# A change to a kernel

A Trainium2 kernel in raw Bass. Each change is traced through the code before it is run; then its result is given, and at the end why.

## The inputs

From the reference program:

~~~python
D_MODEL = 1024
BATCH = 1
SEQ = 256
DEPTH = 1
CTX_LEN = 256
GRID_W = 64
EPS = 1e-6
HG_HEADS = 4
HG_DK = 128
HG_DV = 128
HG_KDIM = HG_HEADS * HG_DK
HG_WIDTH = HG_HEADS * HG_DV
CHUNK = 32
HY_WIDTH = 512
HY_SHORT = 3
HY_EMB = 33
HY_FILTER_HIDDEN = 64
HY_FILTER_SCALE = 0.05
HY_DECAY_TARGET = 1e-2
HY_FAST_PCT = 0.3
HY_SLOW_PCT = 1.5
SPLIT_POINTS = (HG_KDIM, 2 * HG_KDIM, 3 * HG_KDIM, 3 * HG_KDIM + HG_WIDTH,
                3 * HG_KDIM + 2 * HG_WIDTH, 3 * HG_KDIM + 2 * HG_WIDTH + 3 * HY_WIDTH)
IN_WIDTH = 3 * HG_KDIM + 2 * HG_WIDTH + 3 * HY_WIDTH + 2 * D_MODEL
N_GROUPS = 4
EXPERTS_PER_GROUP = 8
TOP_K = 2
D_EXPERT = 512
F32 = jnp.float32
DEPTH_2 = 2
N_EVEN = (DEPTH_2 + 1) // 2
N_ODD = DEPTH_2 // 2
M_HEADS = 4
M_HEAD_DIM = D_MODEL // M_HEADS
M_WIDTH = M_HEADS * M_HEAD_DIM
M_CHUNK = 128
M_CONV = 3
P_WINDOWS = (2, 4, 8, 16)
P_GROUPS = len(P_WINDOWS)
P_GROUP_DIM = D_MODEL // P_GROUPS
P_WIDTH = P_GROUPS * P_GROUP_DIM
N_GATE = 4 * M_HEADS
def setup_inputs(seed=0):
    out = dict(first_inputs(seed))
    for name, value in second_inputs(seed + 1).items():
        if name != "x":
            out[name + "_2"] = value
    return out
def setup_inputs(seed=0):
    import zlib
    import numpy as np
    out = dict(_drawn_inputs(seed))
    spreads = {}
    factors = {'ctx': 7.865,
     'c_ctx': 8.0,
     'ada_b': 2.954,
     'norm1_g': 3.154,
     'hgrn_lb': 4.976,
     'hgrn_norm_g': 6.464,
     'hy_conv_b': 8.0,
     'hy_filt_b1': 3.851,
     'hy_filt_freq1': 5.291,
     'hy_filt_freq2': 6.272,
     'moe_router_g_b': 8.0,
     'moe_router_e_b': 4.723,
     'b_mod_2': 2.702,
     'g_pre_2': 3.625,
     'g_post_2': 6.809,
     'ab_mnorm_2': 8.0,
     'ab_pool_scale_2': 8.0,
     'c_sink_2': 64.0}
    for name, (base, spread) in spreads.items():
        noise = np.random.default_rng([zlib.crc32(name.encode()), seed]).standard_normal(out[name].shape)
        drawn = base * np.exp(spread * noise) if base else spread * noise
        out[name] = __import__('jax').numpy.asarray(drawn.astype(out[name].dtype))
    for name, factor in factors.items():
        out[name] = (out[name] * factor).astype(out[name].dtype)
    return out
~~~

## The kernel

This version passes the check below. Parts that the changes do not touch are left out, as marked.

~~~python
from contextlib import ExitStack
import numpy as np
import concourse.bass as bass
from concourse import mybir
F32 = mybir.dt.float32
I32 = mybir.dt.int32
ALU = mybir.AluOpType
ACT = mybir.ActivationFunctionType
AXX = mybir.AxisListType.X
P = 128
D = 1024
DT = D // P
T = 256
TT = T // P
T2 = 2 * T
EPS = 1e-6
BIG = 1e30
H1, DK, CHUNK = 4, 128, 32
NCH = T // CHUNK
# ... lines 20 to 26 stand in the diff
AH, AKV, AD = 16, 4, 64
# ... lines 28 to 34 stand in the diff
    COL[_n] = (_at, _w)
    _at += _w
NVEC = _at
def shape_constants():
    c = {}
    t = np.arange(T)
    quarter = D // 4
    omega = (1.0 / (10000.0 ** (np.arange(quarter, dtype=np.float32) / np.float32(quarter)))).astype(np.float32)
    def axis_emb(pos):
        a = pos.astype(np.float32)[:, None] * omega[None, :]
        return np.concatenate([np.sin(a), np.cos(a)], -1)
    pos = np.concatenate([axis_emb(t // 64), axis_emb(t % 64)], -1).astype(np.float32)
# ... lines 47 to 79 left out
    same = s // CHUNK == q // CHUNK
# ... lines 81 to 83 left out
    c["slot_no"] = np.tile(np.arange(CAP), (P, 1))
# ... lines 85 to 103 left out
    return {k: np.ascontiguousarray(v if v.dtype == np.int32 else v.astype(np.float32)) for k, v in c.items()}
def layout(inputs):
# ... lines 106 to 110 left out
    gb, gate_w = np.zeros(P, np.float32), np.zeros((P, DT, P), np.float32)
    off = i["ab_w_in_2"].shape[2] - 4 * MH
    for n, at in enumerate((0, 64, 32, 96)):
        s = slice(n * MH, (n + 1) * MH)
        gb[at:at + MH] = i["ab_b_gate_2"][0, s]
        gate_w[:, :, at:at + MH] = i["ab_w_in_2"][0, :, off:][:, s].reshape(DT, P, MH).transpose(1, 0, 2)
# ... lines 117 to 123 stand in the diff
    a["cvec"] = np.stack([v.reshape(DT, P) for v in (i["c"], i["c_ctx"], i["c_2"], i["c_ctx_2"])]).transpose(2, 1, 0)
    a["x"], a["ctx"], a["ctx_2"] = tokens(i["x"]), tokens(i["ctx"]), tokens(i["ctx_2"])
    a["fcol"] = np.stack([i["hy_filt_b1"][0], i["hy_filt_freq1"][0], i["hy_filt_b2"][0], i["hy_filt_freq2"][0]], 1)
# ... lines 127 to 133 left out
    heads = [8 * m + g + 4 * half for m in range(2) for g in range(4) for half in range(2)]
    order = np.concatenate([np.arange(h * AD, (h + 1) * AD) for h in heads])
    w = a["c_w_in_2"]
    a["c_w_in_2"] = np.concatenate([w[:, order], w[:, D:D + 512], w[:, D + 512:][:, order]], 1)
# ... lines 138 to 152 left out
        self.tensor, self.words, self.at = tensor, words, 0
# ... lines 154 to 156 left out
        self.at = mark
    def take(self, *shape):
        n = int(np.prod(shape))
        n_even = n + n % 2
        assert self.at + n_even <= self.words, (self.at, n_even, self.words)
        flat = self.tensor[:, self.at:self.at + n]
        self.at += n_even
        if len(shape) == 1:
            return flat
        names = "abcdef"[:len(shape)]
        spec = f"p ({' '.join(names)}) -> p {' '.join(names)}"
        return flat.rearrange(spec, **{k: v for k, v in zip(names[1:], shape[1:])})
def bc(ap, shape):
    return ap.broadcast_to(shape)
def build(nc, d, out):
    ctx = ExitStack()
    with ctx:
        def sb(name, shape, dt=F32):
            return ctx.enter_context(nc.sbuf_tensor(name, shape, dt))
        def sem(name):
            return ctx.enter_context(nc.semaphore(name))
        ident = sb("ident", [P, P])
# ... lines 179 to 187 left out
        X = sb("X", [P, DT, T2])
        H = sb("H", [P, DT, T2])
        rstd = sb("rstd", [P, T2])
        ring = sb("ring", [P, RING, SLOT])
# ... lines 192 to 198 left out
        WORK = 33100
        work = sb("work", [P, WORK])
        ar = Arena(work, WORK)
        bank = [ctx.enter_context(nc.psum_tensor(f"bank{i}", [P, 512], F32)) for i in range(8)]
        def vec(name, a=0, b=None):
            at, w = COL[name]
            return vecs[:, at + a:at + (w if b is None else b)]
        slot_filled = [sem(f"slot_filled{i}") for i in range(RING)]
        last_use = {}
        stage_done = sem("stage_done")
# ... lines 209 to 213 left out
        class Chain:
            def __init__(self, eng, s):
                self.eng, self.s, self.n = eng, s, 0
            def link(self, ins):
                self.n += 1
                ins.then_inc(self.s, 1)
                self.eng.wait_ge(self.s, self.n)
        stages = {"pe": 0, "act": 0, "dve": 0}
        def stage_end(eng, who):
            stages[who] += 1
            eng.drain().then_inc(stage_done, 1)
            eng.wait_ge(stage_done, 3 * stages[who])
        chunks = []
        slot_until = [(-RING + s, None) for s in range(RING)]
        slot_turns = [0] * RING
        now = [0]
# ... lines 230 to 243 left out
        for c in range(12):
# ... lines 245 to 248 left out
            in_chunk.append(plan(d["w_in"][c], steps=1, held=7))
            for i in range(hosted):
                mod_chunk.append(plan(mod_src(len(mod_chunk)), steps=2))
            now[0] += 2 * max(0, 4 - hosted)
# ... lines 253 to 256 left out
        moe_slots = sorted(range(RING), key=lambda s: slot_until[s][0])
        before_moe = [slot_until[s][1] for s in moe_slots]
        n_moe = 3 * NG * NE
        AB = (0, 1, 2, 3, 4, 5, 10, 11, 12, 13, 6, 7, 8, 9)
        second = [d["ab_w_in_2"][c] for c in AB] + [d["ab_w_out_2"][r] for r in range(4)]
# ... lines 262 to 268 stand in the diff
        AT_C = AT_SECOND + 18
        AT_CO = AT_C + 5
        def chunk_wait(pe, c):
            _, s, turns, _ = chunks[c]
            pe.wait_ge(slot_filled[s], 16 * turns)
        def slot_k(c, k, a, b):
            return ring[:, chunks[c][1], k * 512 + a:k * 512 + b]
        def slot_w(c, k, a, b):
            return ring[:, chunks[c][1], k * 1024 + a:k * 1024 + b]
        def load_chunk(sp, c):
            src, s, _, displaced = chunks[c]
            if displaced is not None:
                sp.wait_ge(*last_use[displaced])
            sp.dma_start(ring[:, s, :], src).then_inc(slot_filled[s], 16)
# ... lines 283 to 312 left out
        def std_act(act, n):
# ... lines 314 to 316 left out
            nc.scalar.activation(rstd[:, 0:n // 4], bank[NORM_BANK[u]][:, 0:n // 4], ACT.Sqrt, bias=epsc[:], scale=1.0 / D).then_inc(std_done, 1)
# ... lines 318 to 330 left out
        def modulate_dve(dve, both):
            rows = norm_rows_dve(dve)
            for k in range(DT):
                for j in range(1 + both):
                    s = slice(j * T, (j + 1) * T)
                    nc.vector.scalar_tensor_tensor(out=H[:, k, s], in0=X[:, k, s], scalar=coef[:, j, k:k + 1],
                                                   in1=rows[:, s], op0=ALU.mult, op1=ALU.mult).then_inc(scaled, 1)
# ... lines 338 to 371 left out
        def loads_act(act):
# ... lines 373 to 377 left out
            act.dma_start(ident[:], d["ident"]).then_inc(vecs_in, 16)
# ... lines 379 to 398 left out
        def mod_cols_pe(pe, m):
# ... lines 400 to 404 left out
            nc.tensor.transpose(bank[4][:, 0:P], modrow[:, m % 2, :], ident[:]).then_inc(mcol_mm, 1)
        def mod_step_dve(dve, m):
# ... lines 407 to 409 left out
            mod, b, at = (mod1, "ada_b", 4 * m) if m < 12 else (mod2, "bm2", 4 * (m - 12))
            nc.vector.tensor_tensor(mod[:, at:at + 4, :], bank[4][:, 0:P].rearrange("p (g r) -> p g r", r=32)[:, :, 0:2],
                                    bc(vec(b, at, at + 4).unsqueeze(2), [P, 4, 2]), ALU.add).then_inc(mcol_out, 1)
# ... lines 413 to 461 left out
        def mod_dve(dve, chain):
# ... lines 463 to 489 left out
            nc.vector.tensor_tensor(lbt, lbv, bc(lbc.unsqueeze(1), [P, 2, 8]), ALU.subtract).then_inc(lb_e, 1)
# ... lines 491 to 515 left out
        def proj_tile(pe, c, j, rhs, n, last, kt=DT, weight=slot_k):
# ... lines 517 to 525 left out
        def proj_first(pe, c, rhs, n, modulated, extra=None):
# ... lines 527 to 614 left out
        def gla_pe(pe):
# ... lines 616 to 634 left out
            for dr in range(2):
                pe.wait_ge(gq_done, 3 * dr + 2)
                for t in range(TT):
                    for h in range(H1):
                        s = slice(h * T + t * P, h * T + (t + 1) * P)
                        mm = nc.tensor.matmul(bank[n][:, h * P:(h + 1) * P], ge[:, dr, 1, s], ge[:, dr, 0, s], start=True, stop=True,
                                              skip_group_check=True)
# ... lines 642 to 663 left out
            for i in range(NCH):
# ... lines 665 to 676 left out
                for dr in range(2):
                    cidx = i if dr == 0 else NCH - 1 - i
                    for h in range(H1):
                        c0 = (h % 2) * T + cidx * CHUNK
                        mm = nc.tensor.matmul(bank[6 + h // 2][:, c0:c0 + CHUNK], st_all[:, i % 2, dr, h, :],
                                              cum[:, 0, dr, h, cidx * CHUNK:(cidx + 1) * CHUNK], start=False, stop=(i == NCH - 1),
                                              skip_group_check=True)
# ... lines 684 to 690 left out
        def gla_act(act, chain):
# ... lines 692 to 707 left out
            for dr in range(2):
                ins = nc.scalar.copy(st_all[:, 0, dr, :, :].rearrange("p h v -> p (h v)"), bank[4 + dr][:])
            ins.then_inc(st_ready, 1)
# ... lines 711 to 729 left out
        def gla_dve(dve, chain):
# ... lines 731 to 734 left out
            for dr in range(2):
                for h in range(H1):
                    n = dr * H1 + h
                    ins = nc.vector.tensor_scalar(sn[:, :, dr, h, :], sn[:, :, dr, h, :], omlb[:, n:n + 1], None, ALU.mult)
# ... lines 739 to 741 left out
            for dr in range(2):
# ... lines 743 to 746 left out
                nc.vector.tensor_tensor(cu, cu, lf, ALU.subtract).then_inc(dif_done, 1)
# ... lines 748 to 756 left out
            for dr in range(2):
# ... lines 758 to 760 left out
                shape = [P, H1 * NCH, CHUNK]
                nc.vector.tensor_tensor(dif[:, dr, :].rearrange("p (c s) -> p c s", s=CHUNK), b3, bc(b3[:, :, ref:ref + 1], shape),
                                        ALU.subtract).then_inc(dif_done, 1)
                nc.vector.tensor_tensor(ge[:, dr, 2, :].rearrange("p (c s) -> p c s", s=CHUNK), bc(b3[:, :, end:end + 1], shape), b3,
                                        ALU.subtract).then_inc(dif_done, 1)
# ... lines 766 to 787 left out
            for i in range(NCH - 1):
                for dr in range(2):
# ... lines 790 to 794 left out
                    for h in range(H1):
                        ins = nc.vector.scalar_tensor_tensor(out=st_all[:, (i + 1) % 2, dr, h, :], in0=st_all[:, i % 2, dr, h, :],
                                                             scalar=etot[:, dr, h * NCH + cidx:h * NCH + cidx + 1],
                                                             in1=bank[2 * (i % 2) + dr][:, h * P:(h + 1) * P], op0=ALU.mult, op1=ALU.add)
                    ins.then_inc(st_ready, 1)
# ... lines 800 to 856 left out
        def hy_dve(dve, chain):
# ... lines 858 to 867 left out
            for b in range(2):
# ... lines 869 to 872 left out
                nc.vector.tensor_tensor(ys[:, b, :], ys[:, b, :], tmp, ALU.subtract).then_inc(ys_done, 1)
# ... lines 874 to 879 left out
                chain.link(nc.vector.scalar_tensor_tensor(out=ybT[:, j, :], in0=hyu[:, j, :], scalar=vec("hyd", j, j + 1), in1=y, op0=ALU.mult, op1=ALU.add))
# ... lines 881 to 925 left out
        def merge_dve(dve, chain):
            dve.wait_ge(proj_out, 20 + 12 + 16)
            for j in range(DT):
# ... lines 929 to 932 left out
                ins = nc.vector.tensor_tensor(mix[:, j, :], mtmp[:, 0, :], mtmp[:, 1, :], ALU.add)
                ins.then_inc(mix_done, 1)
# ... lines 935 to 938 left out
                                               in1=X[:, j, 0:T], op0=ALU.mult, op1=ALU.add).then_inc(x1_done, 1)
            norm_inv_dve(dve, T)
        ar.to(0)
# ... lines 942 to 948 stand in the diff
        tri = ar.take(P)
        member = ar.take(TT, NX)
        count = ar.take(1)
        lg = ar.take(TT, 36)
# ... lines 953 to 960 stand in the diff
            for t in range(TT):
                for k in range(DT):
                    mm = nc.tensor.matmul(bank[t][:, 0:36], H[:, k, t * P:(t + 1) * P], router_w[:, k, :], start=(k == 0), stop=(k == DT - 1))
                mm.then_inc(rt_mm, 1)
            for t in range(TT):
                for k in range(DT):
                    mm = nc.tensor.transpose(bank[2 + 2 * t + k // 4][:, (k % 4) * P:(k % 4 + 1) * P], H[:, k, t * P:(t + 1) * P], ident[:])
# ... lines 968 to 971 left out
            nc.tensor.matmul(bank[0][:, 0:NX], tri, member[:, 0, :], start=True, stop=True)
            nc.tensor.matmul(bank[0][:, NX:2 * NX], ones[:], member[:, 0, :], start=True, stop=False, skip_group_check=True)
# ... lines 974 to 979 stand in the diff
            act.dma_start(X[:, :, T:T2], d["ctx_2"]).then_inc(ctx2_in, 16)
            modulate_act(act, mod1, 24, False)
# ... lines 982 to 989 left out
        def router_dve(dve, chain):
# ... lines 991 to 1006 left out
            V.tensor_tensor(ex4, g4, bc(r1, s4), ALU.subtract).then_inc(rt_x, 1)
# ... lines 1008 to 1020 left out
            V.tensor_tensor(r3, r1, r3, ALU.subtract).then_inc(rt_x, 1)
            L(V.tensor_tensor(tm8, oh1, oh2, ALU.add))
            for g in range(NG):
                ins = V.tensor_tensor(member[:, :, g * NE:(g + 1) * NE], tm8, bc(oh4[:, :, g:g + 1], s8), ALU.mult)
            ins.then_inc(member_out, 1)
# ... lines 1026 to 1029 left out
            L(V.tensor_tensor(r3, r2, r3, ALU.mult))
            L(V.tensor_tensor(oh1, oh1, bc(r2, s8), ALU.mult))
            L(V.tensor_tensor(oh2, oh2, bc(r3, s8), ALU.mult))
# ... lines 1033 to 1048 stand in the diff
        pick_t = ar.take(TT, P)
        psig = ar.take(512)
# ... lines 1051 to 1059 stand in the diff
        pick_ready, pick_w_ready = sem("pick_ready"), sem("pick_w_ready")
# ... lines 1061 to 1088 stand in the diff
            with pe.If(v == 0):
                sparse_pe(pe)
            with pe.Else():
                dense_pe(pe)
        def moe_act(act, chain):
            v = act.value_load(over[0:1, 0:1], min_val=0, max_val=1)
# ... lines 1095 to 1098 left out
        def moe_dve(dve, chain):
            v = dve.value_load(over[0:1, 0:1], min_val=0, max_val=1)
            with dve.If(v == 0):
                sparse_dve(dve)
# ... lines 1103 to 1236 stand in the diff
        ar.to(m_moe)
        hid = ar.take(2, 4, T)
        sig = ar.take(2, 2, 512)
# ... lines 1240 to 1242 left out
        def dense_sync(sp):
            def put(j, src):
                sp.dma_start(ring[:, moe_slots[j % RING], :], src).then_inc(dense_filled[j % RING], 16)
            put(0, expert_src(wg, 0))
            put(1, expert_src(wu, 0))
            put(2, expert_src(wg, 1))
            sp.wait_ge(gate_mm, 2)
            put(3, expert_src(wd, 0))
            sp.wait_ge(up_mm, 2)
            put(4, expert_src(wu, 1))
            with sp.Fori(2, NX) as e:
                for j, (w, back) in enumerate(((wg, 0), (wd, 1), (wu, 0))):
                    if j == 0:
                        sp.wait_ge(gate_mm, e * 2)
                    elif j == 1:
                        sp.wait_ge(down_mm, e * 4 - 4)
                    else:
                        sp.wait_ge(up_mm, e * 2)
                    put(2 + j, expert_src(w, e - back if back else e))
            sp.wait_ge(gate_mm, 2 * NX)
            put(n_moe - 1, expert_src(wd, NX - 1))
        def dense_pe(pe):
            def filled(j, n):
                pe.wait_ge(dense_filled[j % RING], n)
            def narrow(slot, b0, signal):
                for f in range(4):
# ... lines 1269 to 1271 left out
                    if f % 2:
                        mm.then_inc(signal, 1)
            def down(slot, buf, acc_wait):
                for n in range(4):
                    t, half = n // 2, n % 2
                    acc_wait(n)
                    for f in range(4):
                        mm = nc.tensor.matmul(bank[4 + n][:], hid[:, buf, f, t * P:(t + 1) * P], ring[:, slot, f * 1024 + half * 512:f * 1024 + half * 512 + 512],
                                              start=(f == 0), stop=(f == 3))
                    mm.then_inc(down_mm, 1)
# ... lines 1282 to 1288 left out
            def expert(e, first_time, buf):
# ... lines 1290 to 1294 left out
                down(s[3], 1 - buf, (lambda n: None) if first_time else (lambda n: pe.wait_ge(acc_out, e * 4 + (n + 1 - 8))))
# ... lines 1296 to 1302 left out
            pe.wait_ge(hid_out, 2 * NX)
            down(moe_slots[(n_moe - 1) % RING], (NX - 1) % 2, lambda n: pe.wait_ge(acc_out, 4 * NX + n + 1 - 8))
        def dense_act(act):
            def expert(e, buf, first_time):
                for b in range(2):
                    act.wait_ge(gate_mm, e * 2 + (b + 1))
# ... lines 1309 to 1316 left out
        def dense_dve(dve):
            def hidden(e, buf):
                for b in range(2):
                    dve.wait_ge(silu_out, e * 2 + (b + 1))
                    dve.wait_ge(up_mm, e * 2 + (b + 1))
                    nc.vector.tensor_tensor(hid[:, buf, :, :].rearrange("p f t -> p (f t)")[:, b * 512:(b + 1) * 512], sig[:, buf, b, :],
                                            bank[2 + b][:], ALU.mult).then_inc(hid_out, 1)
            def gather(e, guard):
                for n in range(4):
                    t, half = n // 2, n % 2
                    dve.wait_ge(down_mm, e * 4 + (n + 1))
                    if guard:
                        dve.wait_ge(acc_out, e * 4 + (n + 1 - 4))
                    a = acc[:, t, half * 512:(half + 1) * 512]
                    col = comb[:, t, bass.ds(e, 1)] if not isinstance(e, int) else comb[:, t, e:e + 1]
                    nc.vector.scalar_tensor_tensor(out=a, in0=bank[4 + n][:], scalar=col, in1=a, op0=ALU.mult, op1=ALU.add).then_inc(acc_out, 1)
# ... lines 1333 to 1335 left out
            gather(0, False)
            hidden(1, 1)
            with dve.Fori(1, NX - 1, 2) as e:
                gather(e, True)
                hidden(e + 1, 0)
# ... lines 1341 to 1347 stand in the diff
            for j in range(DT):
                if j >= 4:
                    pe.wait_ge(accT_out, j - 3)
                for t in range(TT):
                    mm = nc.tensor.transpose(bank[j % 4][:, t * P:(t + 1) * P], acc[:, t, j * P:(j + 1) * P], ident[:])
# ... lines 1353 to 1362 left out
        def last1_dve(dve, chain):
# ... lines 1364 to 1368 left out
            rows = norm_rows_dve(dve)
# ... lines 1370 to 1440 left out
        def in2_dve(dve, chain):
# ... lines 1442 to 1450 left out
            for n in range(16):
# ... lines 1452 to 1455 left out
                chain.link(nc.vector.tensor_scalar(u, raw[:, n % 3, :, 0:T], vec("acv", n, n + 1), None, ALU.mult))
                chain.link(nc.vector.scalar_tensor_tensor(out=u, in0=raw[:, n % 3, :, 1:T + 1], scalar=vec("acv", 16 + n, 17 + n), in1=u, op0=ALU.mult, op1=ALU.add))
                nc.vector.scalar_tensor_tensor(out=u, in0=raw[:, n % 3, :, 2:T + 2], scalar=vec("acv", 32 + n, 33 + n), in1=u, op0=ALU.mult, op1=ALU.add).then_inc(raw_done, 1)
            dve.wait_ge(pool_in, 32)
            for g in range(NPOOL + 1):
                if g < NPOOL:
                    half = POOLS[g] // 2
# ... lines 1463 to 1471 left out
                    nc.vector.tensor_tensor(o, o, pp[:, 2 * g:2 * g + 2, :, LP:LP + T].rearrange("p k s t -> p (k s) t"), ALU.subtract).then_inc(pm_done, 1)
# ... lines 1473 to 1476 left out
                        nc.vector.scalar_tensor_tensor(out=yp[:, n, :], in0=bank[4 + n % 2][:], scalar=vec("psc", n, n + 1), in1=yp[:, n, :],
                                                       op0=ALU.mult, op1=ALU.mult).then_inc(yp_done, 1)
# ... lines 1479 to 1497 left out
        def mgate_act(act, chain):
            act.wait_ge(gates_mm, 1)
            nc.scalar.activation(gr, bank[6][:], ACT.Identity, bias=vec("gb")).then_inc(gr_ready, 1)
# ... lines 1501 to 1508 left out
        def mgate_dve(dve, chain):
# ... lines 1510 to 1523 left out
            for step in range(4):
                for dr in range(2):
                    rows = slice(32 * dr, 32 * dr + 32)
# ... lines 1527 to 1538 left out
            shape = [64, 4, P]
# ... lines 1540 to 1543 left out
            V.tensor_tensor(mdec[R, :], mprev[R, :], mlast[R, :], ALU.subtract).then_inc(w_arg, 1)
# ... lines 1545 to 1565 left out
        def mlstm_pe(pe):
            def prepare(h):
                if h:
                    pe.wait_ge(cst_done, 12 * h)
                for dr in range(2):
                    r = 32 * dr + h
                    nc.tensor.matmul(bank[2 + dr][:], bc(ident[0:64, r:r + 1], [64, P]), negM[0:64, :], start=True, stop=True).then_inc(mb_mm, 1)
# ... lines 1573 to 1619 left out
        def mlstm_act(act, chain):
            def prepare(h):
                for dr in range(2):
                    act.wait_ge(xa_done, 2 * h + dr + 1)
                    for c in range(4):
                        s = slice(c * P, (c + 1) * P)
                        ins = nc.scalar.activation(xe[:, dr, s], xe[:, dr, s], ACT.Exp, bias=mcols[:, 0, c, dr, h:h + 1])
                    ins.then_inc(xe_done, 1)
# ... lines 1628 to 1646 left out
        def mlstm_dve(dve, chain):
            L, V = chain.link, nc.vector
            for h in range(MH):
                for dr in range(2):
# ... lines 1651 to 1653 left out
                    V.tensor_tensor(xe[:, dr, :].rearrange("p (c t) -> p c t", t=P), bank[2 + dr][:].rearrange("p (c t) -> p c t", t=P),
                                    bc(m_mask[:, dr, :].unsqueeze(1), [P, 4, P]), ALU.add).then_inc(xa_done, 1)
# ... lines 1656 to 1761 left out
        def post_dve(dve, chain, layer, both, at_out):
# ... lines 1763 to 1765 left out
                L(V.tensor_tensor(gcoef[:, j, :], vec("gpost", 8 * layer, 8 * layer + 8), mod2[:, 24 * layer + 16:24 * layer + 24, j], ALU.mult))
            norm_inv_dve(dve, n)
            dve.wait_ge(proj_out, at_out)
            rows = norm_rows_dve(dve)
# ... lines 1770 to 1791 left out
                    L(V.scalar_tensor_tensor(out=hT[:, n, :], in0=hT[:, n, :], scalar=vec("mng", n, n + 1), in1=hr[:, h, :], op0=ALU.mult, op1=ALU.mult))
# ... lines 1793 to 1878 left out
        def att_pe(pe):
            for w in range(NW + 3):
                if w < NW:
                    i, t, m, _ = duo(w)
# ... lines 1883 to 1890 left out
                    for a in range(2):
                        nc.tensor.matmul(s0[a][:, o:o + P], ident[:], am[:, t, :], start=False, stop=True, skip_group_check=True).then_inc(as_mm, 1)
# ... lines 1893 to 1901 left out
                if w >= 3:
                    v = w - 3
                    i, t, m, _ = duo(v)
# ... lines 1905 to 1980 left out
        def _(act):
# ... lines 1982 to 1988 left out
        def _(dve):
# ... lines 1990 to 1995 left out
        def _(pe):
            for n, (f, _, _) in enumerate(RUN):
                if f is not None:
# ... lines 1999 to 2001 left out
        def _(sp):
            loads_sync(sp)
            for c in range(N_FIRST):
                loads_rest_sync(sp, c)
# ... lines 2006 to 2011 stand in the diff
            sp.dma_start(out, X[:, :, 0:T]).then_inc(out_done, 16)
            sp.wait_ge(out_done, 16)
def kernel(**inputs):
# ... lines 2015 to 2018 left out
    d = {n: nc.dram_tensor(f"in_{n}", a.shape, mybir.dt.from_np(a.dtype), kind="ExternalInput").ap() for n, a in arrays.items()}
# ... lines 2020 to 2023 left out
    return np.ascontiguousarray(got.transpose(2, 1, 0).reshape(1, T, D))
~~~

## The check

Each version is built for the chip and then run in the instruction-level simulator with its race detector on. The run must end, and the outputs must be finite and agree with the reference within bounds. A version can fail by a data race, a semaphore race, a deadlock, NaN or inf, wrong values, a read of memory that it has not written, or a refusal by the build. The simulator fills memory that was never written with NaN and refuses most reads of bytes that still belong to an earlier tile.

## Change 1, to the kernel above

~~~diff
--- before.py
+++ after.py
@@ -20,7 +20,9 @@
 HYW = 512
 NG, NE, FE = 4, 8, 512
 NX = NG * NE
-CAP = 64
+N_WIDE = 8
+CAP_WIDE, CAP_SLIM = 64, 32
+CAP = CAP_WIDE
 MH, MD = 4, 256
 POOLS = (2, 4, 8, 16)
 PADP = 8
@@ -28,7 +30,7 @@
 SLOT = DT * 512
 RING = 3
 _COLS = [("ada_b", 48), ("n1g", 8), ("n2g", 8), ("fng", 8), ("lb", 16), ("hng", 1), ("cw", 36), ("cb", 12),
-         ("hyd", 4), ("bm2", 48), ("gpre", 16), ("gpost", 16), ("acv", 48), ("mng", 8), ("psc", 8), ("gb", 1)]
+         ("hyd", 4), ("bm2", 48), ("gpre", 16), ("gpost", 16), ("acv", 48), ("mng", 8), ("psc", 8), ("gb", 1), ("lane", 1)]
 COL = {}
 _at = 0
 for _n, _w in _COLS:
@@ -117,7 +119,7 @@
     vectors = {"ada_b": i["ada_b"], "n1g": i["norm1_g"], "n2g": i["norm2_g"], "fng": i["final_norm_g"], "lb": i["hgrn_lb"],
                "hng": i["hgrn_norm_g"], "cw": i["hy_conv_w"], "cb": i["hy_conv_b"], "hyd": i["hy_d"], "bm2": i["b_mod_2"],
                "gpre": i["g_pre_2"], "gpost": i["g_post_2"], "acv": i["ab_conv_2"], "mng": i["ab_mnorm_2"],
-               "psc": i["ab_pool_scale_2"], "gb": gb}
+               "psc": i["ab_pool_scale_2"], "gb": gb, "lane": np.tile(np.arange(NX, dtype=np.float32), P // NX)}
     a = shape_constants()
     a["vecs"] = np.concatenate([cols(vectors[n]) for n, _ in _COLS], 1)
     a["gate_w"] = gate_w
@@ -262,7 +264,7 @@
         second += [d["c_w_in_2"][c] for c in range(5)] + [d["c_w_out_2"][c] for c in range(2)]
         AT_SECOND = N_FIRST
         for s, i in zip(moe_slots, range(RING)):
-            slot_until[s] = (now[0] + i, "experts")
+            slot_until[s] = (now[0] + i, "experts" if i < 2 else "experts' last")
         now[0] += RING
         for src in second:
             plan(src)
@@ -942,7 +944,9 @@
         comb = ar.take(TT, NG * NE)
         acc = ar.take(TT, D)
         hrows = ar.take(TT, D)
-        place = ar.take(TT, NX + 2)
+        place = ar.take(TT, NX)
+        comb_s = ar.take(TT, NX)
+        ids = ar.take(NX).bitcast(I32)
         slot_no = ar.take(CAP)
         over = ar.take(1).bitcast(I32)
         m_moe = ar.mark()
@@ -953,8 +957,14 @@
         r1, r2, r3, r4 = ar.take(TT, 1), ar.take(TT, 1), ar.take(TT, 1), ar.take(TT, 1)
         eq4, key4, oh4, ex4 = ar.take(TT, 4), ar.take(TT, 4), ar.take(TT, 4), ar.take(TT, 4)
         el, eq8, key8, oh1, oh2, tm8 = (ar.take(TT, 8) for _ in range(6))
+        by_expert = ar.take(TT, 2 * NX)
+        by_lane = ar.take(T)
+        key_row, key_col = ar.take(2 * NX), ar.take(1)
+        above, rank, ranked = ar.take(NX), ar.take(1), ar.take(NX)
+        last_col = ar.take(2)
         ctx2_in, rt_mm, rt_x, rt_e = sem("ctx2_in"), sem("rt_mm"), sem("rt_x"), sem("rt_e")
         tables_in, hrow_mm, member_out, place_mm = sem("tables_in"), sem("hrow_mm"), sem("member_out"), sem("place_mm")
+        lane_mm, lane_out, ids_out = sem("lane_mm"), sem("lane_out"), sem("ids_out")
         def router_pe(pe):
             for k in range(DT):
                 pe.wait_ge(hmod, 2 * DT + k + 1)
@@ -974,6 +984,20 @@
             nc.tensor.matmul(bank[0][:, NX:2 * NX], tri, member[:, 1, :], start=False, stop=True, skip_group_check=True)
             nc.tensor.matmul(bank[1][:, 0:NX], ones[:], member[:, 0, :], start=True, stop=False)
             nc.tensor.matmul(bank[1][:, 0:NX], ones[:], member[:, 1, :], start=False, stop=True).then_inc(place_mm, 1)
+            pe.wait_ge(lane_out, 1)
+            nc.tensor.transpose(bank[0][0:2 * NX, 0:P], key_row, ident[:])
+            for t in range(TT):
+                mm = nc.tensor.transpose(bank[1][0:2 * NX, t * P:(t + 1) * P], by_expert[:, t, :], ident[:])
+            mm.then_inc(lane_mm, 1)
+            pe.wait_ge(lane_out, 2)
+            for t in range(TT):
+                for half in range(2):
+                    rows = slice(half * NX, (half + 1) * NX)
+                    nc.tensor.matmul(bank[6 + half][:, t * NX:(t + 1) * NX], by_lane[rows, t * P:(t + 1) * P], ranked[rows, :],
+                                     start=True, stop=True, skip_group_check=True)
+            nc.tensor.matmul(bank[6][:, 4 * NX:5 * NX], bc(vec("lane")[0:NX, :], [NX, P]), ranked[0:NX, :], start=True, stop=True, skip_group_check=True)
+            nc.tensor.matmul(bank[6][:, 5 * NX:6 * NX], bc(key_col[0:NX, :], [NX, P]), ranked[0:NX, :],
+                             start=True, stop=True, skip_group_check=True).then_inc(lane_mm, 1)
         def router_act(act, chain):
             act.dma_start(tri, d["tri"]).then_inc(tables_in, 16)
             act.dma_start(slot_no, d["slot_no"]).then_inc(tables_in, 16)
@@ -1033,16 +1057,32 @@
             L(V.tensor_tensor(oh1, oh1, oh2, ALU.add))
             for g in range(NG):
                 L(V.tensor_tensor(comb[:, :, g * NE:(g + 1) * NE], oh1, bc(oh4[:, :, g:g + 1], s8), ALU.mult))
-            L(V.memset(place, -1.0))
             dve.wait_ge(place_mm, 1)
-            L(V.tensor_tensor(place[:, :, 0:NX], bank[0][:, 0:2 * NX].rearrange("p (t e) -> p t e", e=NX), member, ALU.mult))
-            L(V.tensor_scalar(place[:, :, 0:NX], place[:, :, 0:NX], -1.0, None, ALU.add))
-            L(V.tensor_reduce(count, bank[1][:, 0:NX], AXX, ALU.max))
-            L(V.tensor_scalar(over, count, float(CAP), None, ALU.is_gt))
+            L(V.tensor_tensor(by_expert[:, :, 0:NX], bank[0][:, 0:2 * NX].rearrange("p (t e) -> p t e", e=NX), member, ALU.mult))
+            L(V.tensor_copy(by_expert[:, :, NX:2 * NX], comb))
+            L(V.scalar_tensor_tensor(out=key_row[:, 0:NX], in0=bank[1][:, 0:NX], scalar=float(NX), in1=slot_no[:, 0:NX], op0=ALU.mult, op1=ALU.subtract))
+            V.tensor_copy(key_row[:, NX:2 * NX], key_row[:, 0:NX]).then_inc(lane_out, 1)
+            dve.wait_ge(lane_mm, 1)
+            both = slice(0, 2 * NX)
+            L(V.tensor_copy(key_col[both, :], bank[0][both, 0:1]))
+            L(V.tensor_scalar(above[both, :], key_row[both, 0:NX], key_col[both, :], None, ALU.is_gt))
+            L(V.tensor_reduce(rank[both, :], above[both, :], AXX, ALU.add))
+            L(V.tensor_copy(by_lane[both, :], bank[1][both, 0:T]))
+            V.tensor_scalar(ranked[both, :], slot_no[both, 0:NX], rank[both, :], None, ALU.is_equal).then_inc(lane_out, 1)
+            dve.wait_ge(lane_mm, 2)
+            L(V.tensor_copy(ids, bank[6][:, 4 * NX:5 * NX]))
+            L(V.tensor_scalar(last_col[:, 0:1], bank[6][:, 5 * NX:5 * NX + 1], float(NX * CAP_WIDE + 1), None, ALU.is_ge))
+            L(V.tensor_scalar(last_col[:, 1:2], bank[6][:, 5 * NX + N_WIDE:5 * NX + N_WIDE + 1], float(NX * CAP_SLIM + 1), None, ALU.is_ge))
+            V.tensor_tensor(over, last_col[:, 0:1], last_col[:, 1:2], ALU.max).then_inc(ids_out, 1)
+            L(V.tensor_scalar(place.rearrange("p t e -> p (t e)"), bank[6][:, 0:2 * NX], -1.0, None, ALU.add))
+            L(V.tensor_copy(comb_s.rearrange("p t e -> p (t e)"), bank[7][:, 0:2 * NX]))
         ar.to(m_moe)
         moe_ring_free = sem("moe_ring_free")
         wg, wu, wd = d["moe_w_gate"], d["moe_w_up"], d["moe_w_down"]
-        NPAIR = NX // 2
+        PASSES = [(N_WIDE + 4 * i, 4) for i in range((NX - N_WIDE) // 4)] + [(2 * i, 2) for i in range(N_WIDE // 2)]
+        NPASS = len(PASSES)
+        HALF = SLOT // 2
+        NHALF = 8
         gath = ar.take(DT, P)
         pick = ar.take(TT, P)
         pick_w = ar.take(TT, P)
@@ -1051,9 +1091,15 @@
         phid = ar.take(512)
         phid_t = ar.take(4, P)
         py = ar.take(D)
-        extra = work[:, WORK - 3 * SLOT:WORK].rearrange("p (s w) -> p s w", w=SLOT)
-        pair_slot = [ring[:, s, :] for s in moe_slots] + [extra[:, i, :] for i in range(3)]
-        pair_in = [sem(f"pair_in{i}") for i in range(6)]
+        extra = work[:, WORK - 2 * HALF:WORK].rearrange("p (s w) -> p s w", w=HALF)
+        half_slot = [ring[:, s, i * HALF:(i + 1) * HALF] for s in moe_slots for i in range(2)] + [extra[:, i, :] for i in range(2)]
+        step_in = [sem(f"step_in{i}") for i in range(4)]
+        step_used = sem("step_used")
+        load_at, filled_to = [], []
+        for p, (_, experts) in enumerate(PASSES):
+            for i in range(6):
+                load_at.append(load_at[-1] + PASSES[(6 * p + i - 1) // 6][1] if load_at else 0)
+                filled_to.append(16 * experts + (filled_to[-4] if len(filled_to) >= 4 else 0))
         gate_mm, up_mm, down_mm, silu_out, hid_out = sem("gate_mm"), sem("up_mm"), sem("down_mm"), sem("silu_out"), sem("hid_out")
         gath_mm, phid_mm, pick_mm, scat_mm = sem("gath_mm"), sem("phid_mm"), sem("pick_mm"), sem("scat_mm")
         gath_out, phid_t_out, pick_t_out, py_out = sem("gath_out"), sem("phid_t_out"), sem("pick_t_out"), sem("py_out")
@@ -1061,28 +1107,28 @@
         def expert_src(w, e):
             s = w[e:e + 1] if isinstance(e, int) else w[bass.ds(e, 1), :, :]
             return s.rearrange("e p n -> p (e n)")
-        def pair_loads(sp, p, first_time):
-            for j, (w, used) in enumerate(((wg, gate_mm), (wu, up_mm), (wd, down_mm))):
-                if not first_time:
-                    sp.wait_ge(used, p * 2 if w is wd else p)
-                for b in range(2):
-                    i = 2 * j + b
-                    if first_time:
-                        if i < 3:
-                            sp.wait_ge(*last_use[before_moe[i]])
-                        else:
-                            sp.wait_ge(stage_done, 3 * 5)
-                    sp.dma_start(pair_slot[i], expert_src(w, p * 2 + b)).then_inc(pair_in[i], 16)
+        def half_src(w, e, half):
+            return w[bass.ds(e, 1), :, half * HALF:(half + 1) * HALF].rearrange("e p n -> p (e n)")
+        def sparse_sync(sp):
+            for p, (first, experts) in enumerate(PASSES):
+                e = [sp.value_load(ids[0:1, first + i:first + i + 1], min_val=0, max_val=NX - 1) for i in range(experts)]
+                for j, w in enumerate((wg, wu, wd)):
+                    for half in range(2):
+                        n = 6 * p + 2 * j + half
+                        for i in range(experts):
+                            at = load_at[n] + i
+                            if at >= NHALF:
+                                sp.wait_ge(step_used, step_of[at - NHALF] + 1)
+                            sp.dma_start(half_slot[at % NHALF], half_src(w, e[i], half)).then_inc(step_in[n % 4], 16)
+        step_of = [n for n in range(6 * NPASS) for _ in range(PASSES[n // 6][1])]
         def moe_sync(sp):
-            pair_loads(sp, 0, True)
-            sp.wait_ge(stage_done, 3 * 6)
+            sp.wait_ge(ids_out, 1)
+            sp.wait_ge(stage_done, 3 * 5)
             v = sp.value_load(over[0:1, 0:1], min_val=0, max_val=1)
             with sp.If(v == 0):
-                with sp.Fori(1, NPAIR) as p:
-                    pair_loads(sp, p, False)
+                sparse_sync(sp)
             with sp.Else():
-                for s in pair_in:
-                    sp.wait_ge(s, 16)
+                sp.wait_ge(stage_done, 3 * 6)
                 dense_sync(sp)
         def moe_pe(pe):
             v = pe.value_load(over[0:1, 0:1], min_val=0, max_val=1)
@@ -1103,134 +1149,129 @@
             with dve.Else():
                 dense_dve(dve)
         def sparse_pe(pe):
-            def gather(n):
-                pe.wait_ge(pick_ready, n)
+            def gather(p):
+                pe.wait_ge(pick_ready, p + 1)
                 for k in range(DT):
                     for t in range(TT):
                         mm = nc.tensor.matmul(bank[2 + k // 4][:, (k % 4) * P:(k % 4 + 1) * P], hrows[:, t, k * P:(k + 1) * P], pick[:, t, :],
                                               start=(t == 0), stop=(t == 1), skip_group_check=True)
                     if k % 4 == 3:
                         mm.then_inc(gath_mm, 1)
-            def both(b, i, x, signal):
-                for k in range(DT):
-                    for e in range(2):
-                        rows = slice(e * CAP, (e + 1) * CAP)
-                        mm = nc.tensor.matmul(bank[b][rows, :], x[:, k, rows], pair_slot[i + e][:, k * 512:(k + 1) * 512],
-                                              start=(k == 0), stop=(k == DT - 1), skip_group_check=True)
-                mm.then_inc(signal, 1)
-            def scatter(n, start, stop):
-                pe.wait_ge(pick_t_out, n)
-                pe.wait_ge(py_out, n * 2)
+            def project(p, b, n):
+                experts = PASSES[p][1]
+                w = P // experts
+                for half in range(2):
+                    pe.wait_ge(step_in[(n + half) % 4], filled_to[n + half])
+                    for k in range(4 * half, 4 * half + 4):
+                        for e in range(experts):
+                            rows = slice(e * w, (e + 1) * w)
+                            mm = nc.tensor.matmul(bank[b][rows, :], gath[:, k, rows], half_slot[(load_at[n + half] + e) % NHALF][:, (k % 4) * 512:(k % 4 + 1) * 512],
+                                                  start=(k == 0), stop=(k == DT - 1), skip_group_check=True)
+                    mm.then_inc(step_used, 1)
+            def down(p, n):
+                experts = PASSES[p][1]
+                w = P // experts
+                for half in range(2):
+                    pe.wait_ge(step_in[(n + half) % 4], filled_to[n + half])
+                    for f in range(2 * half, 2 * half + 2):
+                        for side in range(2):
+                            for e in range(experts):
+                                rows = slice(e * w, (e + 1) * w)
+                                at = (f % 2) * D + side * 512
+                                mm = nc.tensor.matmul(bank[2 + side][rows, :], phid_t[:, f, rows], half_slot[(load_at[n + half] + e) % NHALF][:, at:at + 512],
+                                                      start=(f == 0), stop=(f == 3), skip_group_check=True)
+                    mm.then_inc(step_used, 1)
+            def scatter(p):
+                pe.wait_ge(pick_t_out, p + 1)
+                pe.wait_ge(py_out, 2 * p + 2)
                 for t in range(TT):
                     for half in range(2):
                         mm = nc.tensor.matmul(bank[4 + 2 * t + half][:], pick_t[:, t, :], py[:, half * 512:(half + 1) * 512],
-                                              start=start, stop=stop, skip_group_check=True)
+                                              start=(p == 0), stop=(p == NPASS - 1), skip_group_check=True)
                 return mm
-            def pair(p, first_time, last):
-                pe.wait_ge(gath_out, p * 2 + 2)
-                pe.wait_ge(pair_in[0], p * 16 + 16)
-                pe.wait_ge(pair_in[1], p * 16 + 16)
-                both(0, 0, gath, gate_mm)
-                if not first_time:
-                    scatter(p, p_is_second[0], False)
-                    p_is_second[0] = False
-                pe.wait_ge(pair_in[2], p * 16 + 16)
-                pe.wait_ge(pair_in[3], p * 16 + 16)
-                both(1, 2, gath, up_mm)
-                if not last:
-                    gather(p + 2)
+            gather(0)
+            for p in range(NPASS):
+                pe.wait_ge(gath_out, 2 * p + 2)
+                project(p, 0, 6 * p)
+                if p:
+                    scatter(p - 1)
+                project(p, 1, 6 * p + 2)
+                if p < NPASS - 1:
+                    gather(p + 1)
                 pe.wait_ge(hid_out, p + 1)
                 for f in range(4):
                     mm = nc.tensor.transpose(bank[0][:, f * P:(f + 1) * P], phid[:, f * P:(f + 1) * P], ident[:])
                 mm.then_inc(phid_mm, 1)
-                pe.wait_ge(pick_w_ready, p + 1)
+                pe.wait_ge(pick_w_ready, 2 * p + 2)
                 for t in range(TT):
                     mm = nc.tensor.transpose(bank[1][:, t * P:(t + 1) * P], pick_w[:, t, :], ident[:])
                 mm.then_inc(pick_mm, 1)
-                if not last:
-                    pe.wait_ge(gath_out, p * 2 + 4)
+                if p < NPASS - 1:
+                    pe.wait_ge(gath_out, 2 * p + 4)
                 pe.wait_ge(phid_t_out, p + 1)
-                pe.wait_ge(pair_in[4], p * 16 + 16)
-                pe.wait_ge(pair_in[5], p * 16 + 16)
-                for half in range(2):
-                    for f in range(4):
-                        for e in range(2):
-                            rows = slice(e * CAP, (e + 1) * CAP)
-                            at = f * D + half * 512
-                            mm = nc.tensor.matmul(bank[2 + half][rows, :], phid_t[:, f, rows], pair_slot[4 + e][:, at:at + 512],
-                                                  start=(f == 0), stop=(f == 3), skip_group_check=True)
-                    mm.then_inc(down_mm, 1)
-            p_is_second = [True]
-            gather(1)
-            pair(0, True, False)
-            pair(1, False, False)
-            with pe.Fori(2, NPAIR - 1) as p:
-                pair(p, False, False)
-            pair(NPAIR - 1, False, True)
-            scatter(NPAIR, False, True).then_inc(scat_mm, 1)
+                down(p, 6 * p + 4)
+            scatter(NPASS - 1).then_inc(scat_mm, 1)
         def sparse_act(act):
-            def take_gathered(n):
-                act.wait_ge(gath_mm, n)
+            def take_gathered(p):
+                act.wait_ge(gath_mm, 2 * p + 1)
                 nc.scalar.copy(gath[:, 0:4, :].rearrange("p k s -> p (k s)"), bank[2][:]).then_inc(gath_out, 1)
-            def pair(p, first_time, last):
-                act.wait_ge(gate_mm, p + 1)
-                if not first_time:
+            take_gathered(0)
+            for p in range(NPASS):
+                act.wait_ge(step_used, 6 * p + 2)
+                if p:
                     act.wait_ge(hid_out, p)
                 nc.scalar.activation(psig, bank[0][:], ACT.Silu).then_inc(silu_out, 1)
-                if not last:
-                    take_gathered(p * 2 + 3)
+                if p < NPASS - 1:
+                    act.wait_ge(step_used, 6 * p + 4)
+                    take_gathered(p + 1)
                 act.wait_ge(phid_mm, p + 1)
                 nc.scalar.copy(phid_t.rearrange("p f s -> p (f s)"), bank[0][:]).then_inc(phid_t_out, 1)
-                act.wait_ge(down_mm, p * 2 + 1)
+                act.wait_ge(step_used, 6 * p + 6)
                 nc.scalar.copy(py[:, 0:512], bank[2][:]).then_inc(py_out, 1)
-            take_gathered(1)
-            pair(0, True, False)
-            with act.Fori(1, NPAIR - 1) as p:
-                pair(p, False, False)
-            pair(NPAIR - 1, False, True)
             act.wait_ge(scat_mm, 1)
             for half in range(2):
                 nc.scalar.copy(acc[:, 0, half * 512:(half + 1) * 512], bank[4 + half][:])
         def sparse_dve(dve):
-            def take_gathered(n):
-                dve.wait_ge(gath_mm, n)
+            def take_gathered(p):
+                dve.wait_ge(gath_mm, 2 * p + 2)
                 nc.vector.tensor_copy(gath[:, 4:8, :].rearrange("p k s -> p (k s)"), bank[3][:]).then_inc(gath_out, 1)
-            def of(x, t, e):
-                return x[:, t, e:e + 1] if isinstance(e, int) else x[:, t, bass.ds(e, 1)]
+            def slots(p, x):
+                first, experts = PASSES[p]
+                w = P // experts
+                return x.rearrange("p t (e w) -> p t e w", e=experts), [P, TT, experts, w], first, experts, w
             def make_pick(p):
-                for t in range(TT):
-                    for e in range(2):
-                        ins = nc.vector.tensor_scalar(pick[:, t, e * CAP:(e + 1) * CAP], slot_no, of(place, t, p * 2 + e), None, ALU.is_equal)
-                ins.then_inc(pick_ready, 1)
+                o, shape, first, experts, w = slots(p, pick)
+                nc.vector.tensor_tensor(o, bc(slot_no[:, 0:w].unsqueeze(1).unsqueeze(1), shape), bc(place[:, :, first:first + experts].unsqueeze(3), shape),
+                                        ALU.is_equal).then_inc(pick_ready, 1)
             def make_pick_w(p):
-                for t in range(TT):
-                    for e in range(2):
-                        ins = nc.vector.tensor_scalar(pick_w[:, t, e * CAP:(e + 1) * CAP], slot_no, of(place, t, p * 2 + e),
-                                                      of(comb, t, p * 2 + e), ALU.is_equal, ALU.mult)
-                ins.then_inc(pick_w_ready, 1)
-            def pair(p, last):
-                dve.wait_ge(up_mm, p + 1)
+                o, shape, first, experts, w = slots(p, pick_w)
+                i = 2 * p + 1
+                nc.vector.tensor_tensor(o, bc(slot_no[:, 0:w].unsqueeze(1).unsqueeze(1), shape), bc(place[:, :, first:first + experts].unsqueeze(3), shape),
+                                        ALU.is_equal).then_inc(pick_w_ready, 1)
+                dve.wait_ge(pick_w_ready, i)
+                nc.vector.tensor_tensor(o, o, bc(comb_s[:, :, first:first + experts].unsqueeze(3), shape), ALU.mult).then_inc(pick_w_ready, 1)
+            make_pick(0)
+            make_pick_w(0)
+            take_gathered(0)
+            make_pick(1)
+            for p in range(NPASS):
+                dve.wait_ge(step_used, 6 * p + 4)
                 dve.wait_ge(silu_out, p + 1)
                 nc.vector.tensor_tensor(phid, psig, bank[1][:], ALU.mult).then_inc(hid_out, 1)
-                if last:
+                if p == NPASS - 1:
                     nc.vector.sem_inc(moe_ring_free, 1)
                 else:
-                    take_gathered(p * 2 + 4)
+                    take_gathered(p + 1)
                 dve.wait_ge(pick_mm, p + 1)
                 nc.vector.tensor_copy(pick_t.rearrange("p t s -> p (t s)"), bank[1][:, 0:TT * P]).then_inc(pick_t_out, 1)
-                if not last:
+                if p < NPASS - 1:
                     make_pick_w(p + 1)
+                if p < NPASS - 2:
                     make_pick(p + 2)
-                dve.wait_ge(down_mm, p * 2 + 2)
+                dve.wait_ge(step_used, 6 * p + 6)
+                if p == NPASS - 1:
+                    nc.vector.sem_inc(moe_ring_free, 1)
                 nc.vector.tensor_copy(py[:, 512:1024], bank[3][:]).then_inc(py_out, 1)
-            make_pick(0)
-            make_pick_w(0)
-            take_gathered(2)
-            make_pick(1)
-            pair(0, False)
-            with dve.Fori(1, NPAIR - 1) as p:
-                pair(p, False)
-            pair(NPAIR - 1, True)
             dve.wait_ge(scat_mm, 1)
             for half in range(2):
                 nc.vector.tensor_copy(acc[:, 1, half * 512:(half + 1) * 512], bank[6 + half][:])
@@ -1341,7 +1382,7 @@
                 gather(e + 1, True)
                 hidden(e + 2, 1)
             gather(NX - 1, True)
-            nc.vector.sem_inc(moe_ring_free, 1)
+            nc.vector.sem_inc(moe_ring_free, 2)
         accT_mm, accT_out = sem("accT_mm"), sem("accT_out")
         x_first = sem("x_first")
         def last1_pe(pe):
@@ -2006,6 +2047,7 @@
                 load_chunk(sp, c)
             moe_sync(sp)
             last_use["experts"] = (moe_ring_free, 1)
+            last_use["experts' last"] = (moe_ring_free, 2)
             for j in range(len(second)):
                 load_chunk(sp, AT_SECOND + j)
             sp.wait_ge(stage_done, 3 * N_STAGES)
~~~

### Trace

1. The diff in order.
   - Constants: `N_WIDE`, `CAP_WIDE`, `CAP_SLIM`; a `lane` column in `vecs`.
   - `slot_until` names the third MoE slot "experts' last".
   - Arena: `place` shrinks; `comb_s`, `ids` and router scratch are added.
   - `router_pe`: transposes into banks 0 and 1, K=32 matmuls into banks 6 and 7, on `lane_mm` and `lane_out`.
   - `router_dve`: keys, ranks, `ids`, `over`, sorted `place` and `comb_s`, `ids_out`.
   - MoE buffers: 8 half slots, `step_in[4]`, `step_used`, `load_at`, `filled_to`.
   - `sparse_sync`, `moe_sync`, `sparse_pe`, `sparse_act` and `sparse_dve` are rewritten as 10 unrolled passes.
   - `moe_ring_free` now counts to 2, and `last_use` gains a name.

2. Ranking values. `key_row` is 32*count - e, identical in every partition because `ones` makes the counts, and all keys are distinct. The transpose of [128,64] gives `bank[0][0:64, 0:128]`, so `key_col[p]` is the key of expert p%32. `rank` counts the larger keys, and `ranked[e, r]` is one where r is e's rank. `by_lane` holds positions in rows 0..31 and weights in rows 32..63. The matmuls give token by rank, and the lane matmul gives the expert at each rank. Each sum has one nonzero term.

3. Do the thresholds fit? A count of 65 gives at least 65*32-31 = 2049 = 32*64+1, and 64 gives at most 2048. For slim, 33 gives at least 1025 and 32 at most 1024. Rank 8 is the largest slim key, at column `5*NX+8`. Non-members have position 0, hence `place` -1, matching no slot. The capacities hold.

4. Router order. PE waits `lane_out` 1 before overwriting banks 0 and 1. DVE has by then read bank 0 under a link, and `key_row` follows its linked read of bank 1. The count 2 sits on `ranked`, after linked `key_col` and `by_lane`. DVE waits `lane_mm` 1 and 2, each on the last PE instruction of its group, and the Trainium skill's TensorE page says matmuls complete in program order. `slot_no` is now read in the router stage: the wait for `tables_in` is in left-out lines. PE needs `tri`, which shares that semaphore, and DVE follows through `place_mm`; the printed lines show no unordered read.

5. Could the row tiles collide? Rows 0..31 and 32..63 are different row tiles. `bank[6 + half]` puts them in banks 6 and 7, and the lane and key matmuls use rows 0..31 in bank 6. The Trainium skill's PSUM page forbids different row tiles in one bank at once; here each bank has one row tile. Their `start=True` clears bits, but no group there accumulates later. DVE operands mix at most one PSUM tensor with SBUF.

6. `ids` is written under a link, then `over` increments `ids_out`. SP waits for `ids_out` before either `value_load`. `bitcast(I32)` follows the shape of `over`. The sync path loads 32 values in straight code; the register budget is not in the printed lines.

7. Reused memory. The removed `last_use[before_moe[i]]` waits are replaced by stage 5's end, `stage_done` 15. Stage 6 is the router, since the old code waited 18 before reading `over`; the printed router lines use `router_w` and not the ring. Whether all earlier chunks are used by stage 5 is partly in left-out lines. `extra` begins at 33100-4096 = 29004, above the old start 20812; the added scratch is under 1000 words.

8. Half-slot arithmetic. Passes 0..5 have four experts and 6..9 have two. `load_at` is 0, 4, 8, ..., then 144 at step 36, 146 at 37, and 190 at 59. Four-expert steps alternate halves 0..3 and 4..7. Step 2 starts at 8 and waits for step 0, `step_used` 1. Step 36 maps 144-8=136 to step 34; step 40 maps 144 to step 36. The last step loads 190 and 191 in halves 6 and 7. SP's load order equals PE's use order, and each wait names an earlier step, so no cycle forms.

9. Can one `step_in` wait be met by another step's transfers? Filled values begin 64 for steps 0..3, then 128 for 4..7. Step 4's loads wait `step_used` 3, after PE passed step 0's wait. At step 38, load 148 waits for step 35, past step 34, which shares its semaphore. At step 59, load 190 waits `step_of[182]`, step 55, exactly the prior sharer. Full sums are awaited, as the DMA page requires; no mixing occurs.

10. Weight layout. `half_src` takes 2048 of 4096 words: k 0..3 or 4..7 of gate and up, f 0..1 or 2..3 of down. The indices `(k % 4) * 512` and `(f % 2) * D + side * 512` agree. Outputs at w=32 start at partitions 0, 32, 64, 96, separate quadrants of one bank, so each `start` clears only its own.

11. PSUM and SBUF reuse for p=0, 5 and 9.
    - `gather(p+1)` overwrites banks 2 and 3: `gath_out` 2p+2 covers gathers, and `scatter(p-1)` waited `py_out` 2p.
    - `down` waits `gath_out` 2p+4; at p=9, 20 was already awaited.
    - `gath` is overwritten only after `step_used` 6p+4 on both engines.
    - Bank 0 waits on `hid_out` then `phid_t_out`; bank 1 on `hid_out` then, through scatter, `pick_t_out`.
    - `psig` waits `hid_out` p, and `phid` is rewritten after the previous pass's transposes.
    - `py` is copied after `step_used` 6p+6, past the older scatter.

12. Picks. `make_pick(1)` follows DVE's `gath_mm` 2 wait, and later ones wait 2p+4. `make_pick_w` waits its first write at 2p+1, and PE waits 2p+2. For p=9 that is 20, matching ten double increments. Operands have partition plus three free dimensions, [2, experts, w], which fits the three 3-D patterns of `s3s3d3_tt`.

13. Does early release free a slot still read? At pass 9 the down steps use `load_at` 188..191, halves 4..7: the third MoE slot and `extra`. The value 1 frees only the first two slots, after `step_used` 58; value 2 follows 60. Dense adds 2 after its last gather. Both waits can be met.

14. Weighing: the riskiest new access is the DMA into shared half slots. `sp.wait_ge(step_used, step_of[at - NHALF] + 1)` together with `filled_to` closes it. Remaining doubt lies in builder limits for many loaded register values and the left-out chunk users. A pass is forecast.

Verdict before the run: it passes the check (chance of passing: 73 in 100).

### Result

The version passed the check. It also gave the right result on a Trainium2 chip.

## Why change 1 passed

A near version failed with a data race:

~~~text
PsumBankConflict: PSUM bank conflict (core 0): PE WRITE(bank6) and the earlier PE WRITE(bank6) both use PSUM bank 6, partitions 0-31, and nothing orders them: the earlier instruction is PE instruction #1677 and engine PE is only synchronized with PE instructions through #1676. PSUM collision: two Tensor Engine matmuls from different row tiles (stationary operands at SBUF partitions 0 and 32, tiling mode 32x128) write the same PSUM bank quadrant (partitions 0-127 and 0-127) without ordering. The PE array runs different row tiles of one tiling mode concurrently; on trn2 this is NRT error 1004 (PSUM_COLLISION) at 4 or more fp32 columns per matmul and silently wrong sums at 1-2 columns.
[cut]
~~~

From that version to this one:

~~~diff
--- before.py
+++ after.py
@@ -994,5 +994,5 @@
                 for half in range(2):
                     rows = slice(half * NX, (half + 1) * NX)
-                    nc.tensor.matmul(bank[6][:, (2 * half + t) * NX:(2 * half + t + 1) * NX], by_lane[rows, t * P:(t + 1) * P], ranked[rows, :],
+                    nc.tensor.matmul(bank[6 + half][:, t * NX:(t + 1) * NX], by_lane[rows, t * P:(t + 1) * P], ranked[rows, :],
                                      start=True, stop=True, skip_group_check=True)
             nc.tensor.matmul(bank[6][:, 4 * NX:5 * NX], bc(vec("lane")[0:NX, :], [NX, P]), ranked[0:NX, :], start=True, stop=True, skip_group_check=True)
@@ -1076,5 +1076,5 @@
             V.tensor_tensor(over, last_col[:, 0:1], last_col[:, 1:2], ALU.max).then_inc(ids_out, 1)
             L(V.tensor_scalar(place.rearrange("p t e -> p (t e)"), bank[6][:, 0:2 * NX], -1.0, None, ALU.add))
-            L(V.tensor_copy(comb_s.rearrange("p t e -> p (t e)"), bank[6][:, 2 * NX:4 * NX]))
+            L(V.tensor_copy(comb_s.rearrange("p t e -> p (t e)"), bank[7][:, 0:2 * NX]))
         ar.to(m_moe)
         moe_ring_free = sem("moe_ring_free")
~~~

The easiest place to break was the set of K=32 matmuls that sort positions and weights by rank. With `rows = slice(half * NX, (half + 1) * NX)`, the stationary operand starts at partition 0 or 32, so the two halves are different row tiles.

The line that keeps them apart is `bank[6 + half][:, t * NX:(t + 1) * NX]`. Half 0 writes only bank 6 and half 1 only bank 7. The lane and key matmuls use rows 0 to 31, the same row tile as half 0, and stay in bank 6. DVE reads `bank[7][:, 0:2 * NX]` after `dve.wait_ge(lane_mm, 2)`. The increment is on the last matmul, and the TensorE page says matmuls complete in program order.

The near version sent both halves to `bank[6][:, (2 * half + t) * NX:...]`. Its columns were disjoint, yet the message reports two PE writes to bank 6 with stationary operands at partitions 0 and 32. The pair is likely half 0 and half 1 of one t, or half 1 and the next half 0. The deciding rule, in the message and in the PSUM page, is that different row tiles may not write one bank quadrant at once. Each matmul has 32 columns, within the error 1004 case the message names. The near version on a chip: not run.

The trace in hindsight. The forecast was right. Step 5 decided it: it named the row-tile rule and matched each half to its bank, which is what the near version's failure tests. Step 14 ranked the half-slot DMA as riskiest, a judgement the near run does not support.

No step that bears on the verdict is found false. One clause of step 5 is too broad: `scatter` later accumulates in banks 6 and 7 over the ten passes, which is harmless because its first matmuls carry `start=(p == 0)`.

The recount agrees at `load_at` 144, 188 and 190, `step_used` 58 and 60, and `pick_w_ready` 20. The pass settles for this build the open doubt in step 6 about 32 loaded values, and reports no fault from the left-out `tables_in` wait in step 4 or the chunk users in step 7. Steps 4 and 7 rested partly on those left-out lines.

To carry over. When matmuls with K=32 and one tiling mode slice their stationary operand at different start partitions, check that the different row tiles write different PSUM bank quadrants or are ordered; disjoint columns of one bank quadrant are not enough.
